# A change to a kernel

A Trainium2 kernel in Tile. Each change is traced through the code before it is run; then its result is given, and at the end why.

## The inputs

From the reference program:

~~~python
D_MODEL = 1024
BATCH = 1
SEQ = 256
DEPTH = 2
N_MIXERS = 4
D_FF = 2816
MEM_LEN = 256
X_HEADS = 4
X_HEAD_DIM = 128
X_WIDTH = X_HEADS * X_HEAD_DIM
POOL_WINDOWS = (2, 4, 8, 16)
POOL_GROUPS = len(POOL_WINDOWS)
POOL_GROUP_DIM = D_MODEL // POOL_GROUPS
DIFF_HEAD_DIM = 64
DIFF_HEADS = D_MODEL // (2 * DIFF_HEAD_DIM)
DIFF_QK = DIFF_HEADS * 2 * DIFF_HEAD_DIM
DIFF_V = DIFF_HEADS * 2 * DIFF_HEAD_DIM
Q_BLOCK = 128
MLSTM_HEADS = 4
MLSTM_HEAD_DIM = D_MODEL // MLSTM_HEADS
MLSTM_CONV = 4
MLSTM_CHUNK = 64
GLA_HEADS = 4
GLA_KEY_DIM = D_MODEL // 2 // GLA_HEADS
GLA_VALUE_DIM = D_MODEL // GLA_HEADS
GLA_GATE_RANK = 16
GLA_TAU = 16.0
GLA_CHUNK = 64
NORM_EPS = 1e-6
SUBLN_EPS = 1e-5
POOL_IN = D_MODEL + X_WIDTH
DIFF_IN = 2 * DIFF_QK + DIFF_V + X_WIDTH
MLSTM_IN = 4 * D_MODEL + 2 * MLSTM_HEADS + X_WIDTH
GLA_IN = 2 * GLA_HEADS * GLA_KEY_DIM + 2 * D_MODEL + GLA_GATE_RANK + X_WIDTH
MIX_OUT = D_MODEL + X_WIDTH
DEPTH_2 = 1
N_MEM = 256
NEG_INF = -1e30
def setup_inputs(seed=0):
    out = dict(first_inputs(seed))
    for name, value in second_inputs(seed + 1).items():
        if name != "x":
            out[name + "_2"] = value
    return out
def setup_inputs(seed=0):
    import zlib
    import numpy as np
    out = dict(_drawn_inputs(seed))
    spreads = {}
    factors = {'mem_norm_g': 5.274, 'diff_norm_g': 3.784}
    for name, (base, spread) in spreads.items():
        noise = np.random.default_rng([zlib.crc32(name.encode()), seed]).standard_normal(out[name].shape)
        drawn = base * np.exp(spread * noise) if base else spread * noise
        out[name] = __import__('jax').numpy.asarray(drawn.astype(out[name].dtype))
    for name, factor in factors.items():
        out[name] = (out[name] * factor).astype(out[name].dtype)
    return out
~~~

## The kernel

This version passes the check below. Parts that the changes do not touch are left out, as marked.

~~~python
import heapq
import math
from contextlib import ExitStack
import numpy as np
import concourse.bass as bass
import concourse.bacc as _bacc
import concourse.tile as _tile
from concourse import mybir
from concourse.bass_utils import run_bass_kernel_spmd as _run
F32 = mybir.dt.float32
FR = mybir.dt.float32r
AF = mybir.ActivationFunctionType
OP = mybir.AluOpType
AX = mybir.AxisListType
P = 128
D = 1024
S = 256
DFF = 2816
NF = DFF // P
EPS = 1e-6
SUB_EPS = 1e-5
LAM_INIT = 0.8 - 0.6 * math.exp(-0.3 * 1)
TOK = (slice(0, 128), slice(128, 256))
BOTH = slice(0, 256)
class Operand:
    def __init__(self, slots, per=2):
        self.slots, self.per = slots, per
        self.done = set()
    def get(self, k, h, cols):
        return self.slots[k // self.per][:, k % self.per, h, cols]
    def both(self, k):
        return self.slots[k // self.per][:, k % self.per].rearrange("p h n -> p (h n)")
    def mark(self, ks, ts=(0, 1)):
        self.done.update((k, t) for k in ks for t in ts)
    def has(self, ks, ts=(0, 1)):
        return all((k, t) in self.done for k in ks for t in ts)
class Entries:
    def __init__(self, op):
        self.op = op
    def __setitem__(self, k, slot):
        self.op.slots[k // 2] = slot
        self.op.mark((k, k + 1))
def stream_order():
    def ffn(i, tail, head=HEAD):
        seq, done = [], 0
        for f in range(NF):
            seq.append((f"up{i}", f))
            while f >= head and done < NF // 2 - tail and 2 * done + 3 <= f:
                seq.append((f"down{i}", done))
                done += 1
        return seq + [(f"down{i}", j) for j in range(done, NF // 2)]
    run = lambda name, *idx: [(name, i) for i in idx]
    out = ffn(0, TAIL)
    out += run("kv0", 0, 1, 2, 3) + run("pool_w_in", 4, 5, 0, 1, 2, 3) + run("pool_w_group", 0)
    out += run("pool_w_out", 4, 5, 0, 1, 2, 3)
    out += run("kv1", 0) + ffn(1, TAIL) + run("kv1", 1) + ffn(2, TAIL)
    out += run("kv1", 2, 3) + run("diff_w_in", 8, 9, 10, 11, 12, 13, 0, 4, 1, 5, 2, 6, 3, 7)
    out += run("diff_w_out", 4, 5, 0, 1, 2, 3)
    out += ffn(3, TAIL, 4)
    out += run("w_in", 6, 7, 0, 1, 2, 3, 8, 9, 4, 5, 10, 11) + run("w_out", 0, 1, 2, 3)
    out += run("w_ckv", 0, 1, 2, 3) + run("w_cq", 0, 1, 2, 3) + run("w_ckv", 4, 5, 6, 7) + run("w_co", 0, 1, 2, 3)
    out += ffn(4, TAIL, 4)
    return out
HEAD = 2
TAIL = 3
LEAD = 4
DIFF_DELAY = 8.0
SEG = ((0, slice(0, 128)), (1, slice(128, 384)))
class Net:
    def __init__(self, ctx, tc, A, out):
        self.tc, self.nc, self.A, self.out = tc, tc.nc, A, out
        pool = lambda name, bufs, **kw: ctx.enter_context(tc.tile_pool(name=name, bufs=bufs, **kw))
        self.const = pool("const", 1)
        self.raws = pool("raws", 3)
        self.wsp = pool("wsp", 2 * LEAD)
        self.act = pool("act", 18)
        self.rows = pool("rows", 4)
# ... lines 78 to 81 left out
        self.clock = 0.0
        self.pending, self.seq, self.polling = [], 0, False
        self.order = stream_order()
        self.ready, self.n_load, self.n_raw, self.n_used = [], 0, 0, 0
        self.raw_tiles = []
    def defer(self, dt, fn):
        self.seq += 1
        heapq.heappush(self.pending, (self.clock + dt, self.seq, fn))
    def tick(self, us):
        self.clock += us
        if self.polling:
            return
        self.polling = True
        while self.pending and self.pending[0][0] <= self.clock:
            heapq.heappop(self.pending)[2]()
        self.polling = False
    def until(self, cond):
        polling, self.polling = self.polling, True
        while not cond():
            heapq.heappop(self.pending)[2]()
        self.polling = polling
    def aslot(self, shape=(P, 2, 2, 256)):
        return self.act.tile(list(shape), FR, name="aslot", tag="act")
    def operand(self, n):
        return Operand([self.aslot() for _ in range(n // 2)])
    def row(self, shape=(P, D)):
        return self.rows.tile(list(shape), F32, name="row", tag="row")
    def hrow(self, shape):
        return self.hrows.tile(list(shape), F32, name="hrow", tag="hrow")
    def sm(self, n):
        return self.small.tile([P, n], F32, name="sm", tag="sm")
    def bank(self):
        return self.pmm.tile([P, 512], F32, name="mm", tag="mm")
    def abank(self):
        return self.pacc.tile([P, 512], F32, name="acc", tag="acc")
    def advance(self, want):
        while self.n_load < min(want, len(self.order)):
            while self.n_raw < min(self.n_load + 3, len(self.order)):
                name, idx = self.order[self.n_raw]
                raw = self.raws.tile([P, 2048], F32, name="raw")
                self.nc.sync.dma_start(raw, self.A[name][idx])
                self.raw_tiles.append(raw)
                self.n_raw += 1
            raw = self.raw_tiles.pop(0)
            halves = []
            for i in range(2):
                src = raw[:, i * 1024:(i + 1) * 1024]
                wh = self.wsp.tile([P, 1024], FR, name="wh")
                wl = self.wsp.tile([P, 1024], FR, name="wl")
                self.nc.scalar.activation(wh, src, AF.Copy)
                self.nc.vector.tensor_tensor(wl, src, wh.bitcast(F32), op=OP.subtract)
                halves.append((wh, wl))
            self.ready.append(halves)
            self.n_load += 1
    def load(self, name, idx):
        assert self.order[self.n_used] == (name, idx), (self.order[self.n_used], name, idx)
        self.n_used += 1
        self.advance(self.n_used)
        return self.ready.pop(0)
    def mms(self, jobs, opened=False):
        n = len(jobs)
        for i, (ps, l, r) in enumerate(jobs):
            self.nc.tensor.matmul(ps, l, r, start=(i == 0 and not opened), stop=(i == n - 1), skip_group_check=True)
            self.tick(max(0.107, ps.shape[-1] / 2400.0))
    @staticmethod
    def three(ps, lh, ll, rh, rl):
        return [(ps, lh, rh), (ps, lh, rl), (ps, ll, rh)]
    def ws(self, halves, x, combined=True):
        self.until(lambda: x.has(range(8)))
        out = []
        for m in range(2):
            ps = self.bank()
            jobs = []
            for k in range(8):
                wh, wl = halves[k // 4]
                c = slice((k % 4) * 256 + m * 128, (k % 4) * 256 + m * 128 + 128)
                jobs += [(ps, wh[:, c], x.both(k)), (ps[:, 256:512], wl[:, c], x.get(k, 0, BOTH))]
            self.mms(jobs)
            out.append(self.combine(ps) if combined else ps)
        return out
    def combine(self, ps, dst=None):
        t = self.hrow([P, 256]) if dst is None else dst
        self.nc.scalar.copy(t, ps[:, 256:512])
        self.nc.vector.tensor_tensor(t, ps[:, 0:256], t, op=OP.add)
        return t
    def rows_proj(self, name, i0, x, sink):
        hv = [self.load(name, i0), self.load(name, i0 + 1)]
        for t in range(2):
            self.until(lambda: x.has(range(8), (t,)))
            ps = self.bank()
            jobs = []
            for k in range(8):
                wh, wl = hv[k // 4][(k % 4) // 2]
                c = slice((k % 2) * 512, (k % 2) * 512 + 512)
                jobs += self.three(ps, x.get(k, 0, TOK[t]), x.get(k, 1, TOK[t]), wh[:, c], wl[:, c])
            self.mms(jobs)
            sink(ps, t)
    def down(self, accs, halves, x, j, t, last):
        ks = (2 * j, 2 * j + 1)
        self.until(lambda: x.has(ks, (t,)))
        jobs = []
        for i, k in enumerate(ks):
            wh, wl = halves[i]
            xh, xl = x.get(k, 0, TOK[t]), x.get(k, 1, TOK[t])
            jobs += [(n, l, w) for l, w in ((xh, wh), (xh, wl), (xl, wh)) for n in range(2)]
        if last:
            jobs.sort(key=lambda job: job[0])
        for i, (n, l, w) in enumerate(jobs):
            st = (t, n) not in accs
            if st:
                accs[t, n] = self.abank()
            self.nc.tensor.matmul(accs[t, n], l, w[:, n * 512:(n + 1) * 512], start=st,
                                  stop=last and i in (5, 11), skip_group_check=True)
            self.tick(0.213)
    def split(self, src, hi, lo, scale=None):
        nc = self.nc
        if scale is None:
            nc.scalar.activation(hi, src, AF.Copy)
            nc.vector.tensor_tensor(lo, src, hi.bitcast(F32), op=OP.subtract)
        else:
            nc.scalar.activation(hi, src, AF.Copy, scale=scale)
            nc.vector.scalar_tensor_tensor(lo, src, scale, hi.bitcast(F32), op0=OP.mult, op1=OP.subtract)
    def gain(self, src):
        g = self.row()
        self.nc.sync.dma_start(g, src.partition_broadcast(P))
        return g
    def rstd(self, ms, n):
        rs = self.sm(n)
        half = self.mhalf if n == 1 else self.mhalf.to_broadcast([P, n])
        self.nc.gpsimd.tensor_tensor(rs, ms, half, op=OP.pow)
        return rs
    def meansq(self, src, junk):
        nc = self.nc
        ss = self.sm(2)
        for i in range(2):
            nc.scalar.activation(junk[i], src[i], AF.Square, scale=1.0 / 32.0, accum_out=ss[:, i:i + 1])
        ms = self.sm(1)
        nc.vector.scalar_tensor_tensor(ms, ss[:, 0:1], EPS, ss[:, 1:2], op0=OP.add, op1=OP.add)
        return self.rstd(ms, 1)
    def transpose_rows(self, y, dst, t, n, k0=0, scale=None):
        nc = self.nc
        for b in range(0, n, 4):
            ps = self.bank()
            m = min(4, n - b)
            for j in range(m):
                nc.tensor.transpose(ps[:, j * 128:(j + 1) * 128], y[:, (b + j) * 128:(b + j + 1) * 128], self.ident)
            self.tick(0.107 * m)
            for j in range(0, m, 2):
                s = dst.slots[(k0 + b + j) // 2]
                src = ps[:, j * 128:(j + 2) * 128].rearrange("p (k n) -> p k n", k=2)
                sc = scale(b + j) if callable(scale) else scale
                self.split(src, s[:, :, 0, TOK[t]], s[:, :, 1, TOK[t]], sc)
        dst.mark(range(k0, k0 + n), (t,))
    def norm_T(self, x, g, dst, t, delay=5.0):
        nc = self.nc
        y = self.row()
        yh = (y[:, 0:512], y[:, 512:1024])
        xh = (x[:, 0:512], x[:, 512:1024])
        rs = self.meansq(xh, yh)
        for i in range(2):
            nc.vector.scalar_tensor_tensor(yh[i], xh[i], rs, g[:, i * 512:(i + 1) * 512], op0=OP.mult, op1=OP.mult)
        self.defer(delay, lambda: self.transpose_rows(y, dst, t, 8))
    def resid(self, t, factor, accs):
        for n in range(2):
            c = slice(n * 512, n * 512 + 512)
            self.nc.vector.scalar_tensor_tensor(self.X[t][:, c], accs[t, n], factor, self.X[t][:, c],
                                                op0=OP.mult, op1=OP.add)
# ... lines 249 to 262 left out
    def consts(self):
        nc, c = self.nc, self.const
        self.ident = c.tile([P, P], F32, name="ident")
        nc.gpsimd.memset(self.ident, 0.0)
        nc.gpsimd.affine_select(out=self.ident, in_=self.ident, compare_op=OP.not_equal, fill=1.0, base=0,
                                pattern=[[-1, P]], channel_multiplier=1)
        self.mhalf = c.tile([P, 1], F32, name="mhalf")
        nc.gpsimd.memset(self.mhalf, -0.5)
    def late_consts(self):
        nc, c = self.nc, self.const
        self.identr = c.tile([P, P], FR, name="identr")
        nc.scalar.activation(self.identr, self.ident, AF.Copy)
        for name in ("dist", "mask"):
            raw = self.hrow([P, 384])
            nc.sync.dma_start(raw, self.A["c_" + name])
            t = c.tile([P, 384], FR, name=name)
            nc.scalar.activation(t, raw, AF.Copy)
            setattr(self, name, t)
        self.rope = c.tile([P, 2, 160], F32, name="rope")
        nc.sync.dma_start(self.rope, self.A["c_rope"])
        self.cnt = c.tile([P, 64], F32, name="cnt")
        nc.sync.dma_start(self.cnt, self.A["c_cnt"])
        self.pscale = c.tile([P, 8], F32, name="pscale")
        nc.sync.dma_start(self.pscale, self.A["pool_scale"])
        dg = c.tile([P, 1], F32, name="dg")
        nc.sync.dma_start(dg, self.A["diff_norm_g"])
        self.dgain = c.tile([P, 1], F32, name="dgain")
        nc.vector.tensor_scalar(self.dgain, dg, 1.0 - LAM_INIT, None, op0=OP.mult)
        lp = self.hrow([P, 4, 64])
        nc.sync.dma_start(lp.rearrange("p a d -> p (a d)"), self.A["diff_lambda"].partition_broadcast(P))
        pr = self.hrow([P, 2, 64])
        for i in range(2):
            nc.vector.tensor_tensor(pr[:, i], lp[:, 2 * i], lp[:, 2 * i + 1], op=OP.mult)
        self.lsum = c.tile([P, 2], F32, name="lsum")
        nc.vector.tensor_reduce(self.lsum, pr, axis=AX.X, op=OP.add)
    def lam(self):
        nc = self.nc
        ex = self.sm(2)
        nc.scalar.activation(ex, self.lsum, AF.Exp)
        self.neglam = self.const.tile([P, 1], F32, name="neglam")
        nc.vector.tensor_tensor(self.neglam, ex[:, 1:2], ex[:, 0:1], op=OP.subtract)
        nc.vector.tensor_scalar(self.neglam, self.neglam, -LAM_INIT, None, op0=OP.add)
    def mem_norm(self, src, g_src):
        dst = self.operand(8)
        g = self.gain(g_src)
        for t in range(2):
            m = self.row()
            self.nc.sync.dma_start(m, src[TOK[t]])
            self.norm_T(m, g, dst, t)
        return dst
    def proj_T(self, name, i, x, dst, k0, scale=None):
        s = self.aslot()
        for m, y in enumerate(self.ws(self.load(name, i), x)):
            self.split(y, s[:, m, 0], s[:, m, 1], scale)
        assert len(dst.slots) == k0 // 2
        dst.slots.append(s)
        dst.mark((k0, k0 + 1))
    def values(self, name, i0, blocks, x, out):
        for n, b in enumerate(blocks):
            def sink(ps, t, b=b):
                s = self.aslot([P, 2, 512])
                self.split(ps, s[:, 0], s[:, 1])
                out[t, b] = s
            self.rows_proj(name, i0 + 2 * n, x, sink)
        return out
    def ffn(self, i, x, head=HEAD):
        nc = self.nc
        up, dn = f"up{i}", f"down{i}"
        hid = Operand([])
        accs = {}
        hv = [self.load(up, f) for f in range(head)]
        for f in range(0, head, 2):
            hid.slots.append(self.aslot())
        for t in range(2):
            self.until(lambda: x.has(range(8), (t,)))
            for f0 in range(0, head, 2):
                ps = self.bank()
                jobs = []
                for f in range(2):
                    for k in range(8):
                        wh, wl = hv[f0 + f][k // 4]
                        c = slice((k % 4) * 256, (k % 4) * 256 + 256)
                        jobs += self.three(ps[:, f * 256:(f + 1) * 256], x.get(k, 0, TOK[t]), x.get(k, 1, TOK[t]),
                                           wh[:, c], wl[:, c])
                self.mms(jobs)
                g, h = self.hrow([P, 2, P]), self.hrow([P, 2, P])
                p4 = ps.rearrange("p (f a n) -> p f a n", f=2, a=2)
                nc.scalar.activation(g, p4[:, :, 0], AF.Silu)
                nc.vector.tensor_tensor(h, g, p4[:, :, 1], op=OP.mult)
                self.defer(1.5, lambda h=h, t=t, f0=f0: self.transpose_rows(h.rearrange("p f n -> p (f n)"), hid, t,
                                                                            2, f0))
        nd, done = NF // 2, 0
        for f in range(head, NF):
            ps = self.ws(self.load(up, f), x)
            if f % 2 == 0:
                hid.slots.append(self.aslot())
            g, h = self.hrow([P, 256]), self.hrow([P, 256])
            nc.scalar.activation(g, ps[0], AF.Silu)
            nc.vector.tensor_tensor(h, g, ps[1], op=OP.mult)
            s = hid.slots[f // 2]
            self.split(h, s[:, f % 2, 0], s[:, f % 2, 1])
            hid.mark((f,))
            while done < nd - TAIL and 2 * done + 3 <= f:
                hd = self.load(dn, done)
                for t in range(2):
                    self.down(accs, hd, hid, done, t, False)
                done += 1
        tv = [(j, self.load(dn, j)) for j in range(done, nd)]
        def tail(t):
            for j, h in tv:
                self.down(accs, h, hid, j, t, j == nd - 1)
        return tail, accs
    def outproj(self, name, x, order, n_tail):
        accs = {}
        head, rest = order[:len(order) - n_tail], order[len(order) - n_tail:]
        for j in head:
            hd = self.load(name, j)
            for t in range(2):
                self.down(accs, hd, x, j, t, False)
        tv = [(j, self.load(name, j)) for j in rest]
        def tail(t):
            for j, h in tv:
                self.down(accs, h, x, j, t, j == rest[-1])
        return tail, accs
    def attn(self, q, k, nk, nd, value, served, dst, d0, delay=6.0):
        nc = self.nc
        H = 4
        pT = {}
        def rest(t, p):
            for b in range(0, H, 2):
                ps = self.bank()
# ... lines 394 to 445 left out
    def pool_group(self, ps, g):
# ... lines 447 to 453 left out
        for i in range(g + 1):
            d = 1 << i
            lo = 16 - (w - 2 * d)
            nxt = self.row([P, 2, 272])
            nc.vector.tensor_tensor(nxt[:, :, lo:272], cur[:, :, lo:272], cur[:, :, lo - d:272 - d], op=OP.add)
            cur = nxt
# ... lines 460 to 462 left out
        pl = self.hrow([P, 2, 256])
        nc.vector.scalar_tensor_tensor(pl, cur[:, :, 16:272], 1.0 / w, u[:, :, 16:272], op0=OP.mult, op1=OP.subtract)
        s = self.aslot()
        self.split(pl, s[:, :, 0], s[:, :, 1])
        return s
    def pool_mixer(self, h, kT, v):
        x = Operand({})
        xq = Operand([])
        for i in range(2):
            self.proj_T("pool_w_in", 4 + i, h, xq, 2 * i, 128 ** -0.5)
        xo = Entries(x)
        self.attn(xq, kT, 1, 1, lambda m, hh, j, l: v[m, 0][:, l, hh * 128:(hh + 1) * 128], lambda: True, xo, 8)
        pooled = []
        for g in range(4):
            pooled.append(self.pool_group(self.ws(self.load("pool_w_in", g), h, False), g))
        hv = self.load("pool_w_group", 0)
        def group(g):
            s = self.aslot()
            pg = Operand([pooled[g]])
            for m in range(2):
                ps = self.bank()
                jobs = []
                for c in range(2):
                    w0 = ((g % 2) * 2 + c) * 256 + m * 128
                    wh, wl = hv[g // 2]
                    jobs += [(ps, wh[:, w0:w0 + 128], pg.both(c)),
                             (ps[:, 256:512], wl[:, w0:w0 + 128], pg.get(c, 0, BOTH))]
                self.mms(jobs)
                self.split(self.combine(ps), s[:, m, 0], s[:, m, 1], self.pscale[:, 2 * g + m:2 * g + m + 1])
            xo[2 * g] = s
        group(0)
        group(1)
        group(2)
        self.defer(4.0, lambda: group(3))
        return self.outproj("pool_w_out", x, [4, 5, 0, 1, 2, 3], 3)
    def causal_softmax(self, ps):
        nc = self.nc
        e = self.hrow([P, 384])
        nm, su, r = self.sm(2), self.sm(2), self.sm(2)
        for t, sl in SEG:
            nc.vector.tensor_reduce(nm[:, t:t + 1], ps[:, sl], axis=AX.X, op=OP.max, negate=True)
            nc.scalar.activation(e[:, sl], ps[:, sl], AF.Exp, bias=nm[:, t:t + 1], accum_out=su[:, t:t + 1])
        nc.vector.reciprocal(r, su)
        return e, r
    def head_scores(self, ps, bias, q, k, idx, c):
        rs = slice(64 * c, 64 * c + 64)
        self.mms([(ps[:, 0:384], bias[0], bias[1])])
        for t, (o0, n) in ((0, (0, 128)), (1, (128, 256))):
            qh, ql = (q.slots[idx // 2][rs, idx % 2, l, TOK[t]] for l in range(2))
            kh, kl = (k.slots[idx // 2][rs, idx % 2, l, 0:n] for l in range(2))
            self.mms(self.three(ps[:, o0:o0 + n], qh, ql, kh, kl), opened=True)
    def causal_T(self, w):
        ps = self.bank()
        for b in range(3):
            self.nc.tensor.transpose(ps[:, b * 128:(b + 1) * 128], w[:, b * 128:(b + 1) * 128], self.ident)
        self.tick(0.321)
        s = self.aslot([P, 2, 384])
        self.split(ps[:, 0:384], s[:, 0], s[:, 1])
        return s
    def head_norm(self, ob, eps):
        nc = self.nc
        o4 = ob.rearrange("p (a d) -> p a d", a=4)
        sq = self.hrow([P, 4, 128])
        nc.scalar.activation(sq, o4, AF.Square, scale=128 ** -0.5)
        ss = self.sm(4)
        nc.vector.tensor_reduce(ss, sq, axis=AX.X, op=OP.add)
        nc.vector.tensor_scalar(ss, ss, eps, None, op0=OP.add)
        rs = self.rstd(ss, 4)
        on = self.hrow([P, 4, 128])
        nc.vector.tensor_tensor(on, o4, rs[:, :, None].to_broadcast([P, 4, 128]), op=OP.mult)
        return on
    def diff_scores(self, j, q, k, v, xo):
        nc = self.nc
        rows = []
        for hh in range(2):
            h = 2 * j + hh
            slope = self.hrows.tile([P, P], FR, name="slope", tag="slope", bufs=2)
# ... lines 540 to 551 left out
            rows.append(e0)
        def rest():
            wT = [self.causal_T(w) for w in rows]
            self.defer(1.5, lambda: pv(wT))
        def pv(wT):
# ... lines 557 to 569 left out
            self.defer(4.0, lambda: fin(on))
        def fin(on):
            s = self.aslot()
            ps = self.bank()
            for a in range(4):
                nc.tensor.transpose(ps[:, a * 128:(a + 1) * 128], on[:, a], self.ident)
            self.tick(0.428)
            for t in range(2):
                self.split(ps[:, t * 256:(t + 1) * 256].rearrange("p (h n) -> p h n", h=2), s[:, :, 0, TOK[t]],
                           s[:, :, 1, TOK[t]], self.dgain)
            xo[2 * j] = s
        self.defer(DIFF_DELAY, rest)
    def diff_mixer(self, h, kT, mv):
        v = self.values("diff_w_in", 8, (0, 1), h, {})
        x = Operand({})
        xo = Entries(x)
# ... lines 586 to 596 left out
    def rotate(self, x, cos, sin, dims):
        nc = self.nc
        half = dims // 2
        v = x.rearrange("p (h d) -> p h d", d=64)[:, :, 0:dims]
        xc, xs = self.hrow([P, 8, dims]), self.hrow([P, 8, dims])
        nc.vector.tensor_tensor(xc, v, cos[:, None, :].to_broadcast([P, 8, dims]), op=OP.mult)
        nc.vector.tensor_tensor(xs, v, sin[:, None, :].to_broadcast([P, 8, dims]), op=OP.mult)
        nc.vector.tensor_tensor(v[:, :, 0:half], xc[:, :, 0:half], xs[:, :, half:dims], op=OP.add)
        nc.vector.tensor_tensor(v[:, :, half:dims], xc[:, :, half:dims], xs[:, :, 0:half], op=OP.add)
    def rope_proj(self, i0, h, cos, sin, dims, scale, delay):
        dst = self.operand(4)
        def sink(ps, t):
            y = self.hrow([P, 512])
            self.nc.scalar.copy(y, ps)
            self.rotate(y, self.rope[:, t, cos], self.rope[:, t, sin], dims)
            self.defer(delay, lambda: self.transpose_rows(y, dst, t, 4, 0, scale))
        self.rows_proj("w_in", i0, h, sink)
        return dst
    def moba_scores(self, j, q, k, v, mo):
        nc = self.nc
        rows = []
        for c in range(2):
            ps = self.abank()
            self.head_scores(ps, (self.identr, self.mask), q, k, j, c)
            e, r = self.causal_softmax(ps)
            for t, sl in SEG:
                nc.vector.tensor_scalar(e[:, sl], e[:, sl], r[:, t:t + 1], None, op0=OP.mult)
            rows.append(e)
        def rest():
            for c in range(2):
                pT = self.causal_T(rows[c])
                self.defer(1.2, lambda c=c, pT=pT: pv(c, pT))
        def pv(c, pT):
            ob = self.bank()
            vc = slice(j * 128, (j + 1) * 128)
            for kt, src, o in ((0, slice(0, 256), ob[:, 0:256]), (1, slice(256, 384), ob[:, 128:256])):
                vt = v[kt, 0]
                self.mms(self.three(o, vt[:, 0, vc], vt[:, 1, vc], pT[:, 0, src], pT[:, 1, src]), opened=kt == 1)
            rs = slice(64 * c, 64 * c + 64)
            s = mo.slots[j // 2]
            self.split(ob[rs, 0:256], s[rs, j % 2, 0], s[rs, j % 2, 1])
            self.moba_parts += 1
            if c == 1:
                mo.mark((j,))
        return rest
    def block2_mixer(self, h):
        nc = self.nc
        sl = lambda a, n: slice(a, a + n)
        x = Operand({})
        xo = Entries(x)
        rqk = self.rope_proj(6, h, sl(32, 64), sl(96, 64), 64, lambda a: 0.125 if a else None, 3.0)
        q = self.rope_proj(0, h, sl(0, 16), sl(16, 16), 16, 0.125, 2.0)
        k = self.rope_proj(2, h, sl(0, 16), sl(16, 16), 16, None, 2.0)
        self.until(lambda: rqk.has(range(4)))
        dec = self.row([P, 4, 256])
        nc.sync.dma_start(dec.rearrange("p h n -> p (h n)"), self.A["c_decay"])
        AT = []
        for hd in range(4):
            rs = slice(64 * (hd % 2), 64 * (hd % 2) + 64)
            ps = self.abank()
            for kt, c0, o in ((0, 0, ps[:, 0:256]), (1, 128, ps[:, 256:384])):
                qh, ql = (rqk.slots[0][rs, hd // 2, l, c0:256] for l in range(2))
                kh, kl = (rqk.slots[1][rs, hd // 2, l, TOK[kt]] for l in range(2))
                self.mms(self.three(o, kh, kl, qh, ql), opened=kt == 1)
            a = self.hrow([P, 384])
            nc.vector.tensor_tensor(a[:, 0:256], ps[:, 0:256], dec[:, hd], op=OP.mult)
            nc.vector.tensor_tensor(a[:, 256:384], ps[:, 256:384], dec[:, hd, 0:128], op=OP.mult)
            s = self.aslot([P, 2, 384])
            self.split(a, s[:, 0], s[:, 1])
            AT.append(s)
        mo, ro = Operand([self.aslot() for _ in range(2)]), self.operand(4)
        rv, mv, on = {}, {}, {}
        self.values("w_in", 8, (0,), h, rv)
        def ret_out(t):
            ob = self.bank()
            for hd in range(4):
                vc = slice(hd * 128, (hd + 1) * 128)
                jobs = []
                for kt in range(t + 1):
                    a = (128 * t) if kt == 0 else 256
                    jobs += self.three(ob[:, vc], AT[hd][:, 0, a:a + 128], AT[hd][:, 1, a:a + 128],
                                       rv[kt, 0][:, 0, vc], rv[kt, 0][:, 1, vc])
                self.mms(jobs, opened=hd > 0)
            on[t] = self.head_norm(ob, EPS)
        self.until(lambda: q.has(range(4)) and k.has(range(4)))
        self.moba_parts = 0
        rest = [self.moba_scores(j, q, k, mv, mo) for j in range(2)]
        self.defer(1.5, lambda: ret_out(0))
        self.defer(3.0, lambda: ret_out(1))
        self.defer(5.0, lambda: rest.append(self.moba_scores(2, q, k, mv, mo)))
        self.defer(7.0, lambda: rest.append(self.moba_scores(3, q, k, mv, mo)))
        self.values("w_in", 4, (0,), h, mv)
        self.until(lambda: len(rest) == 4)
        for j in range(4):
            self.defer(1.0 + 3.0 * j, rest[j])
        def sink_g(ps, t):
            gate = self.hrow([P, 512])
            nc.scalar.activation(gate, ps, AF.Silu)
            yf = on[t].rearrange("p h d -> p (h d)")
            nc.vector.tensor_tensor(yf, yf, gate, op=OP.mult)
            self.defer(3.0, lambda: self.transpose_rows(yf, ro, t, 4))
        self.rows_proj("w_in", 10, h, sink_g)
        y = Operand(mo.slots + ro.slots)
        y.has = lambda ks, ts=(0, 1): all((mo if kk < 4 else ro).has((kk % 4,), ts) for kk in ks)
        return self.outproj("w_out", y, [0, 1, 2, 3], 4)
    def cross(self, h, kT, mT):
        q = Operand([])
        for i in range(4):
            self.proj_T("w_cq", i, h, q, 2 * i, 256 ** -0.5)
        v = {}
        x = Operand({})
        value = lambda m, hh, j, l: v[m, hh // 2][:, l, (hh % 2) * 256 + j * 128:(hh % 2) * 256 + j * 128 + 128]
        self.attn(q, kT, 2, 2, value, lambda: len(v) == 4, Entries(x), 0, delay=12.0)
        self.values("w_ckv", 4, (0, 1), mT, v)
        return self.outproj("w_co", x, [0, 1, 2, 3], 4)
    def program(self):
        nc, A = self.nc, self.A
        self.X = [self.const.tile([P, D], F32, name=f"X{t}") for t in range(2)]
        for t in range(2):
            nc.sync.dma_start(self.X[t], A["x"][TOK[t]])
        self.consts()
        def boundary(tail, accs, post, g_src, delay=6.0):
            g = self.gain(g_src)
            dst = self.operand(8)
            for t in range(2):
                tail(t)
                post(t, accs)
                self.norm_T(self.X[t], g, dst, t, delay)
            return dst
        half = lambda t, a: self.resid(t, 0.5, a)
        full = lambda t, a: self.resid(t, 1.0, a)
        g = self.gain(A["norm_g"][0])
        x = self.operand(8)
        for t in range(2):
            self.norm_T(self.X[t], g, x, t)
        tail, accs = self.ffn(0, x)
        self.late_consts()
        mT = self.mem_norm(A["mem"], A["mem_norm_g"])
        x = boundary(tail, accs, half, A["norm_g"][1])
        self.until(lambda: mT.has(range(8)))
        kT = Operand([])
        for i in range(2):
            self.proj_T("kv0", i, mT, kT, 2 * i)
        v = self.values("kv0", 2, (0,), mT, {})
        tail, accs = self.pool_mixer(x, kT, v)
        x = boundary(tail, accs, full, A["norm_g"][2])
        kT = Operand([])
        self.proj_T("kv1", 0, mT, kT, 0)
        tail, accs = self.ffn(1, x)
        x = boundary(tail, accs, half, A["norm_g"][3])
        self.proj_T("kv1", 1, mT, kT, 2)
        tail, accs = self.ffn(2, x)
        x = boundary(tail, accs, half, A["norm_g"][4])
        v = self.values("kv1", 2, (0,), mT, {})
        tail, accs = self.diff_mixer(x, kT, v)
        x = boundary(tail, accs, full, A["norm_g"][5])
        tail, accs = self.ffn(3, x, 4)
        def fin(t, accs):
            self.resid(t, 0.5, accs)
            y = self.row()
            xt = self.X[t]
            rs = self.meansq((xt[:, 0:512], xt[:, 512:1024]), (y[:, 0:512], y[:, 512:1024]))
            nc.vector.scalar_tensor_tensor(xt, xt, rs, gf, op0=OP.mult, op1=OP.mult)
        gf = self.gain(A["final_norm_g"])
        x = boundary(tail, accs, fin, A["g_pre_mix"], 10.0)
        tail, accs = self.block2_mixer(x)
        mT = self.mem_norm(A["mem_2"], A["g_mem"])
        gp = self.gain(A["g_post_mix"])
        x = boundary(tail, accs, lambda t, a: self.resid_norm(t, gp, a), A["g_pre_cross"], 10.0)
        self.until(lambda: mT.has(range(8)))
        kT = Operand([])
        for i in range(4):
            self.proj_T("w_ckv", i, mT, kT, 2 * i)
# ... lines 770 to 774 left out
        for t in range(2):
            tail(t)
            self.resid_norm(t, gp3, accs)
            nc.sync.dma_start(self.out[TOK[t]], self.X[t])
def _stationary(w, cols=None):
    n = w.shape[1] // 256
    return np.ascontiguousarray(w.reshape(8, P, n, 256).transpose(2, 1, 0, 3)).reshape(n, P, 2048)
def _gate_up(w):
    return np.ascontiguousarray(w.reshape(8, P, 2, NF, P).transpose(3, 1, 0, 2, 4)).reshape(NF, P, 2048)
def _down(w):
    n = w.shape[0] // 256
    return np.ascontiguousarray(w.reshape(n, 2, P, D).transpose(0, 2, 1, 3)).reshape(n, P, 2048)
def _rows(w):
    n = w.shape[1] // 512
    return np.ascontiguousarray(w.reshape(2, 4, P, n, 512).transpose(3, 0, 2, 1, 4)).reshape(2 * n, P, 2048)
def _cat(*a):
    return np.concatenate(a, axis=0)
def _tables():
# ... lines 793 to 815 left out
    dec = np.where(df >= 0, np.exp(lg[None, :, None] * np.maximum(df, 0)), 0.0).astype(f).reshape(P, 1024)
    c = np.ascontiguousarray
    return {"c_dist": c(dist), "c_mask": c(mask), "c_rope": c(rope), "c_cnt": c(cnt), "c_decay": c(dec)}
def kernel(**inputs):
    a = {k: np.asarray(v) for k, v in inputs.items()}
    c = np.ascontiguousarray
    ins = {"x": c(a["x"][0]), "mem": c(a["mem"][0]), "mem_2": c(a["mem_2"][0]),
           "norm_g": c(a["norm_g"].reshape(6, D)), "mem_norm_g": a["mem_norm_g"], "final_norm_g": a["final_norm_g"],
           "pool_scale": c(a["pool_scale"].reshape(8, P).T), "diff_norm_g": c(a["diff_norm_g"].reshape(P, 1)),
           "diff_lambda": c(a["diff_lambda"].reshape(256))}
# ... lines 826 to 840 left out
    ins["diff_w_out"] = _down(a["diff_w_out"][0])
    ins["w_in"] = _rows(a["w_in_2"][0])
    ins["w_out"] = _down(a["w_out_2"][0])
    ins["w_cq"] = _stationary(a["w_cq_2"][0])
    ckv = a["w_ckv_2"][0]
    ins["w_ckv"] = _cat(_stationary(ckv[:, :1024]), _rows(ckv[:, 1024:]))
    ins["w_co"] = _down(a["w_co_2"][0])
    ins.update(_tables())
    nc = _bacc.Bacc("TRN2", target_bir_lowering=False, num_devices=1)
    A = {k: nc.dram_tensor(k, v.shape, mybir.dt.from_np(v.dtype), kind="ExternalInput").ap() for k, v in ins.items()}
    out = nc.dram_tensor("out", [S, D], F32, kind="ExternalOutput").ap()
    with _tile.TileContext(nc) as tc:
        with ExitStack() as ctx:
            Net(ctx, tc, A, out).program()
    res = _run(nc, [ins], core_ids=[0])
    return res.results[0]["out"].reshape(1, S, D)
~~~

## The check

Each version is built for the chip and then run in the instruction-level simulator with its race detector on. The run must end, and the outputs must be finite and agree with the reference within bounds. A version can fail by a data race, a semaphore race, a deadlock, NaN or inf, wrong values, a read of memory that it has not written, or a refusal by the build. The simulator fills memory that was never written with NaN and refuses most reads of bytes that still belong to an earlier tile. Tile gives a tile its slot at its first write; tiles of one tag take their slots in the order in which the code first writes them, while other ready work may be reordered; a deadlock over slots is found when the kernel is built.

## Change 1, to the kernel above

~~~diff
--- before.py
+++ after.py
@@ -64,6 +64,10 @@
 HEAD = 2
 TAIL = 3
 LEAD = 4
+HALF_GAP = 1.0
+REFILL = 1.5
+REFILL_GAP = 2.4
+MANUAL = True
 DIFF_DELAY = 8.0
 SEG = ((0, slice(0, 128)), (1, slice(128, 384)))
 class Net:
@@ -96,9 +100,11 @@
             heapq.heappop(self.pending)[2]()
         self.polling = False
     def until(self, cond):
+        while not cond():
+            self.step()
+    def step(self):
         polling, self.polling = self.polling, True
-        while not cond():
-            heapq.heappop(self.pending)[2]()
+        heapq.heappop(self.pending)[2]()
         self.polling = polling
     def aslot(self, shape=(P, 2, 2, 256)):
         return self.act.tile(list(shape), FR, name="aslot", tag="act")
@@ -114,30 +120,39 @@
         return self.pmm.tile([P, 512], F32, name="mm", tag="mm")
     def abank(self):
         return self.pacc.tile([P, 512], F32, name="acc", tag="acc")
-    def advance(self, want):
-        while self.n_load < min(want, len(self.order)):
-            while self.n_raw < min(self.n_load + 3, len(self.order)):
-                name, idx = self.order[self.n_raw]
-                raw = self.raws.tile([P, 2048], F32, name="raw")
-                self.nc.sync.dma_start(raw, self.A[name][idx])
-                self.raw_tiles.append(raw)
-                self.n_raw += 1
-            raw = self.raw_tiles.pop(0)
-            halves = []
-            for i in range(2):
-                src = raw[:, i * 1024:(i + 1) * 1024]
-                wh = self.wsp.tile([P, 1024], FR, name="wh")
-                wl = self.wsp.tile([P, 1024], FR, name="wl")
-                self.nc.scalar.activation(wh, src, AF.Copy)
-                self.nc.vector.tensor_tensor(wl, src, wh.bitcast(F32), op=OP.subtract)
-                halves.append((wh, wl))
-            self.ready.append(halves)
-            self.n_load += 1
+    def convert(self):
+        while self.n_raw < min(self.n_load + 3, len(self.order)):
+            name, idx = self.order[self.n_raw]
+            raw = self.raws.tile([P, 2048], F32, name="raw")
+            self.nc.sync.dma_start(raw, self.A[name][idx])
+            self.raw_tiles.append(raw)
+            self.n_raw += 1
+        if self.n_load == len(self.order):
+            return
+        raw = self.raw_tiles.pop(0)
+        halves = []
+        self.n_load += 1
+        self.ready.append(halves)
+        def half(i):
+            src = raw[:, i * 1024:(i + 1) * 1024]
+            wh = self.wsp.tile([P, 1024], FR, name="wh")
+            wl = self.wsp.tile([P, 1024], FR, name="wl")
+            self.nc.scalar.activation(wh, src, AF.Copy)
+            self.nc.vector.tensor_tensor(wl, src, wh.bitcast(F32), op=OP.subtract)
+            halves.append((wh, wl))
+        half(0)
+        self.defer(HALF_GAP, lambda: half(1))
     def load(self, name, idx):
         assert self.order[self.n_used] == (name, idx), (self.order[self.n_used], name, idx)
         self.n_used += 1
-        self.advance(self.n_used)
-        return self.ready.pop(0)
+        while not self.ready:
+            self.step()
+        h = self.ready.pop(0)
+        self.until(lambda: len(h) == 2)
+        return h
+    def release(self, n=1):
+        for i in range(n):
+            self.defer(REFILL + i * REFILL_GAP, self.convert)
     def mms(self, jobs, opened=False):
         n = len(jobs)
         for i, (ps, l, r) in enumerate(jobs):
@@ -158,6 +173,7 @@
                 jobs += [(ps, wh[:, c], x.both(k)), (ps[:, 256:512], wl[:, c], x.get(k, 0, BOTH))]
             self.mms(jobs)
             out.append(self.combine(ps) if combined else ps)
+        self.release()
         return out
     def combine(self, ps, dst=None):
         t = self.hrow([P, 256]) if dst is None else dst
@@ -175,6 +191,8 @@
                 c = slice((k % 2) * 512, (k % 2) * 512 + 512)
                 jobs += self.three(ps, x.get(k, 0, TOK[t]), x.get(k, 1, TOK[t]), wh[:, c], wl[:, c])
             self.mms(jobs)
+            if t:
+                self.release(2)
             sink(ps, t)
     def down(self, accs, halves, x, j, t, last):
         ks = (2 * j, 2 * j + 1)
@@ -193,6 +211,8 @@
             self.nc.tensor.matmul(accs[t, n], l, w[:, n * 512:(n + 1) * 512], start=st,
                                   stop=last and i in (5, 11), skip_group_check=True)
             self.tick(0.213)
+        if t:
+            self.release()
     def split(self, src, hi, lo, scale=None):
         nc = self.nc
         if scale is None:
@@ -345,6 +365,8 @@
                         jobs += self.three(ps[:, f * 256:(f + 1) * 256], x.get(k, 0, TOK[t]), x.get(k, 1, TOK[t]),
                                            wh[:, c], wl[:, c])
                 self.mms(jobs)
+                if t:
+                    self.release(2)
                 g, h = self.hrow([P, 2, P]), self.hrow([P, 2, P])
                 p4 = ps.rearrange("p (f a n) -> p f a n", f=2, a=2)
                 nc.scalar.activation(g, p4[:, :, 0], AF.Silu)
@@ -490,6 +512,8 @@
                 self.mms(jobs)
                 self.split(self.combine(ps), s[:, m, 0], s[:, m, 1], self.pscale[:, 2 * g + m:2 * g + m + 1])
             xo[2 * g] = s
+            if g == 3:
+                self.release()
         group(0)
         group(1)
         group(2)
@@ -712,8 +736,9 @@
     def program(self):
         nc, A = self.nc, self.A
         self.X = [self.const.tile([P, D], F32, name=f"X{t}") for t in range(2)]
-        for t in range(2):
-            nc.sync.dma_start(self.X[t], A["x"][TOK[t]])
+        nc.sync.dma_start(self.X[0], A["x"][TOK[0]])
+        g = self.gain(A["norm_g"][0])
+        nc.sync.dma_start(self.X[1], A["x"][TOK[1]])
         self.consts()
         def boundary(tail, accs, post, g_src, delay=6.0):
             g = self.gain(g_src)
@@ -725,10 +750,12 @@
             return dst
         half = lambda t, a: self.resid(t, 0.5, a)
         full = lambda t, a: self.resid(t, 1.0, a)
-        g = self.gain(A["norm_g"][0])
         x = self.operand(8)
-        for t in range(2):
-            self.norm_T(self.X[t], g, x, t)
+        self.norm_T(self.X[0], g, x, 0)
+        self.convert()
+        self.norm_T(self.X[1], g, x, 1)
+        for i in range(1, LEAD):
+            self.convert()
         tail, accs = self.ffn(0, x)
         self.late_consts()
         mT = self.mem_norm(A["mem"], A["mem_norm_g"])
@@ -851,6 +878,8 @@
     out = nc.dram_tensor("out", [S, D], F32, kind="ExternalOutput").ap()
     with _tile.TileContext(nc) as tc:
         with ExitStack() as ctx:
+            if MANUAL:
+                ctx.enter_context(tc.manual_schedule())
             Net(ctx, tc, A, out).program()
     res = _run(nc, [ins], core_ids=[0])
     return res.results[0]["out"].reshape(1, S, D)
~~~

### Trace

**Step 1. The hunks in order.**
- Constants: `HALF_GAP`, `REFILL`, `REFILL_GAP` and `MANUAL` are added; `LEAD` stays 4.
- `until` is split into `until` and `step`; this touches the `pending` heap.
- `advance` becomes `convert`. It touches tag `raw` (pool `raws`, 3 buffers) and tags `wh` and `wl` (pool `wsp`, `2 * LEAD` = 8 buffers each). The second half of a block is now deferred.
- `load` takes from `ready` and steps until two halves exist; `release` defers a `convert`.
- `ws`, `rows_proj`, `down`, the `ffn` head and `group` gain calls to `release`.
- `program`: the gain row's load moves between the two X loads, and four `convert` calls surround the second `norm_T`.
- `kernel`: `tc.manual_schedule()` is entered.

**Step 2. `until` and `step`.** `step` saves `polling`, sets it, pops one item, then restores it. The condition now runs with the outer `polling` value, but none of the printed conditions ticks. Nested calls restore their own saved value. This closes at `self.polling = polling`.

**Step 3. `convert`, first trip.** At the start `n_raw` = 0 and `n_load` = 0. `while self.n_raw < min(self.n_load + 3, len(self.order))` runs for 0, 1 and 2, so three DMAs write raw0, raw1 and raw2. The three buffers of `raws` are then all taken. `raw_tiles.pop(0)` gives raw0, and `n_load` becomes 1. `half(0)` reads columns 0 to 1023 of raw0. `self.defer(HALF_GAP, lambda: half(1))` leaves the read of columns 1024 to 2047 for clock 1.0; that read is not yet in the program.

The old loop emitted both halves before it raised `n_load`, so a raw tile had its last reader before the DMA three blocks later was written. The new code raises `n_load` with one reader outstanding. The question is whether the deferred half can land behind the next raw load.

**Step 4. Does the clock move between the startup converts?** The sequence in `program` is `norm_T(X[0])`, `convert()`, `norm_T(X[1])`, then `for i in range(1, LEAD): self.convert()`. Only `tick` pops on time, and only `until`, `load` or `step` pops by force. `norm_T` calls `row`, `meansq`, `rstd`, vector work and `defer`; none of them ticks. `transpose_rows`, which ticks, is itself deferred by 5.0. `consts` and `gain` do not tick. The clock therefore stays at 0.0 and no `half(1)` is emitted through all four converts.

**Step 5. The remaining startup trips.**
- Convert 1: `n_load` = 1, so the bound is 4. `raw` 3 gets its DMA, then `half(0)` of raw1.
- Convert 2: the bound is 5. The DMA of raw4, then `half(0)` of raw2.
- Convert 3: the bound is 6. The DMA of raw5, then `half(0)` of raw3, which reads raw3.

After these, `ffn(0, x)` calls `load`. `ready` holds four lists of length one. `self.until(lambda: len(h) == 2)` pops the earliest item, the one due at 1.0 with the lowest sequence number: `half(1)` of raw0.

The code order on ScalarE, counting only conversions, is raw0 half 0, raw1 half 0, raw2 half 0, raw3 half 0, raw0 half 1.

**Step 6. Slots of `raw`.** Raw3 is the fourth tile of a tag with three buffers. Raw0, raw1 and raw2 each still have a `half(1)` reader to come, so none can be released before that reader. The earliest possible release is raw0's, after its `half(1)`. The waits are then:
- the DMA of raw3 waits for the release of raw0;
- the release of raw0 waits for `half(1)` of raw0;
- `half(1)` of raw0 stands behind `half(0)` of raw3, in code order and on ScalarE;
- `half(0)` of raw3 waits for the DMA of raw3.

This is a closed cycle.

**Step 7. Could reordering open it?** With `manual_schedule`, whose name suggests that the written order is kept, ScalarE would meet raw3's half first. The Trainium skill's PSUM page says the ScalarE queue is strict FIFO, so a blocked activation holds back the later one. If reordering were still allowed, `wh` would be the obstacle: tiles of one tag are first written in code order, and raw3's first `wh` precedes raw0's second `wh`. `wl` on VectorE has the same order. Eight buffers of `wh` are enough for these five tiles, so it is order that binds here, not space. The cycle stands either way.

**Step 8. Could the manual mode give raw3 the old bytes instead?** That would place raw0's second half as a read of bytes handed to another tile. The printed code has no release call on raw0, and a Tile release depends on all accessors of the tile, so the slot wait is the expected behaviour. Some doubt remains because the inside of `manual_schedule` is not printed.

**Step 9. Remaining hunks, briefly.** `rows_proj` releases two blocks after t = 1, and the `ffn` head releases each pair after its last use. `down` releases after t = 1, so a tail of three or four held blocks fits four converted ahead. In the pool mixer, `group(3)` is due 4.0 later, while the first `down` pair costs 24 × 0.213 = 5.1, so it runs before the first output release. The count of converts closes: four plus one per block used. Later, converts from `release(2)` are 2.4 apart against a half gap of 1.0, which normally lets `half(1)` come first in the heap.

**Step 10. X and gain.** X[0], the gain row and X[1] are written by DMA before their readers under the same names. `self.row` has four buffers, and the gain and two `y` rows use three. This closes.

**Step 11. Left-out lines.** Parts of `__init__`, `attn`, `diff_mixer` and others are not printed; the cycle needs only printed lines, `pool("raws", 3)` among them.

**Step 12. Weighing.** The cycle over raw0 and raw3 arises in the first four converts on every schedule, before any FFN matmul. No other fault was found ahead of it. The forecast is a deadlock over slots, met at build; a refused stale read is the lesser alternative.

Verdict before the run: it deadlocks (chance of passing: 4 in 100).

### Result

The version deadlocked.

~~~text
DeadlockException: Deadlock detected!
Tile raw_131 (needed by I-132, InstDMACopy from kernel.py::127) is waiting for a slot of tag 'raw' (without tag= or offset=, a tile's tag is its name) of pool 'raws' (bufs=3); all of that tag's slots are held by raw_111, raw_113, raw_115.
If the tiles on a line above must be live at the same time, raise bufs= for their tag or give some of them another tag.
  line 879, in kernel: with _tile.TileContext(nc) as tc:
~~~

## Trying a fix

Steps 3 to 6 found this: raw_131 is their raw3, and raw_111, raw_113, raw_115 are raw0 to raw2, filling bufs=3. A repair must emit the previous block's second half before any new raw load; doing so inside `convert` also covers overdue refills.

~~~diff
--- before.py
+++ after.py
@@ -89,4 +89,5 @@
         self.ready, self.n_load, self.n_raw, self.n_used = [], 0, 0, 0
         self.raw_tiles = []
+        self.finish = lambda: None
     def defer(self, dt, fn):
         self.seq += 1
@@ -122,4 +123,5 @@
         return self.pacc.tile([P, 512], F32, name="acc", tag="acc")
     def convert(self):
+        self.finish()
         while self.n_raw < min(self.n_load + 3, len(self.order)):
             name, idx = self.order[self.n_raw]
@@ -141,6 +143,10 @@
             self.nc.vector.tensor_tensor(wl, src, wh.bitcast(F32), op=OP.subtract)
             halves.append((wh, wl))
+        def second():
+            if len(halves) == 1:
+                half(1)
         half(0)
-        self.defer(HALF_GAP, lambda: half(1))
+        self.finish = second
+        self.defer(HALF_GAP, second)
     def load(self, name, idx):
         assert self.order[self.n_used] == (name, idx), (self.order[self.n_used], name, idx)
~~~

Each new raw load now follows both readers of the block three earlier, so three buffers suffice. The length test keeps a half from being emitted twice. The four startup blocks write exactly eight `wh` and eight `wl` tiles, and later ones follow a release. The remaining risk is a slot cycle elsewhere under the manual order, or a deferred item in left-out lines popped early by `load`. Chance of passing: 77 in 100.

The patched version deadlocked.

~~~text
DeadlockException: Deadlock detected!
Tile raw_10834 (needed by I-10835, InstDMACopy from kernel.py::129) is waiting for a slot of tag 'raw' (without tag= or offset=, a tile's tag is its name) of pool 'raws' (bufs=3); all of that tag's slots are held by raw_10524, raw_10588, raw_10801.
Tile mm_10794 (needed by I-10795, InstMatmult from kernel.py::547) is waiting for a slot of tag 'mm' (without tag= or offset=, a tile's tag is its name) of pool 'pmm' (bufs=4); all of that tag's slots are held by mm_10583, mm_10753, mm_10781, mm_10787.
Tile hrow_10724 (needed by I-10729, InstActivation from kernel.py::534) is waiting for a slot of tag 'hrow' (without tag= or offset=, a tile's tag is its name) of pool 'hrows' (bufs=8); all of that tag's slots are held by hrow_10530, hrow_10549, hrow_10572, hrow_10618, hrow_10657, hrow_10667, hrow_10686, hrow_10705.
[cut]
~~~

### A second try, on top of the first

The startup fault is gone; it hid one in `block2_mixer`. The message, cut, shows `moba_scores` waiting for hrow_10724 and `causal_T` for mm_10794. Eight score rows stay live until the `rest` calls, beside both `on` tiles: ten against bufs=8. The transposes that free older rows are written later and need mm banks. Bank mm_10583, likely the value projection's, is copied out by a `split` that ScalarE meets only after the blocked exponential into hrow_10724; the conversions freeing raw slots queue behind too. Change 1's `manual_schedule` set this off by keeping that order. A repair must write row-freeing transposes before the last scores. Running `rest[0]` before `moba_scores(3, ...)` keeps at most eight rows live without another buffer.

~~~diff
--- before.py
+++ after.py
@@ -715,9 +715,10 @@
         self.defer(3.0, lambda: ret_out(1))
         self.defer(5.0, lambda: rest.append(self.moba_scores(2, q, k, mv, mo)))
-        self.defer(7.0, lambda: rest.append(self.moba_scores(3, q, k, mv, mo)))
         self.values("w_in", 4, (0,), h, mv)
-        self.until(lambda: len(rest) == 4)
-        for j in range(4):
-            self.defer(1.0 + 3.0 * j, rest[j])
+        self.until(lambda: len(rest) == 3)
+        rest[0]()
+        rest.append(self.moba_scores(3, q, k, mv, mo))
+        for j in range(1, 4):
+            self.defer(3.0 * j - 2.0, rest[j])
         def sink_g(ps, t):
             gate = self.hrow([P, 512])
~~~

Three score pairs and two `on` tiles make eight rows; `rest[0]` frees two before the last pair takes them. `rest[1]`, due 1.0 later, frees two more before the first gate, which follows 24 matmuls of 0.213. The `act` count stays within 18. The count has no spare row, and a further slot cycle in the cross block, whose `attn` is left out, could still show. Chance of passing: 66 in 100.

The patched version passed the check.

The run confirms that both slot cycles are gone at build and that the values hold in the simulator; the version was not run on a chip. The patch cures the faults. It gives up the half gap for three startup blocks and moves the last `moba_scores` out of the value projection. Both tries say what a repair "must" do, which is too strong: the message itself names more buffers or another tag as a way out, and neither was tried. The second message gives line numbers and no functions; that lines 534 and 547 were reached from `block2_mixer` is read from the code, and the pass after a patch to that function alone bears it out. That `manual_schedule` set off the second cycle is an inference: no run of the changed kernel had it off, nor was the second patch run alone.

## Why change 1 failed

A Tile slot is released only after all accessors of its tile, so its last read must not stand behind work that needs the slot. That rule comes from the language. In the original kernel `advance` emitted both halves before it raised `n_load`. The second fault is the same rule on tag `hrow`: the transposes that free score rows must be reachable before the rows that take their slots.

On a chip. The build stops while the instructions are being ordered, so no program exists and nothing reaches a chip.

The trace in hindsight. The forecast was right. Steps 3 to 7 decided it. Step 3 is loose in one clause: where `n_load` is raised both readers are still outstanding, and one is left when `convert` returns. The message settles the doubt of step 8: the fourth tile waits for a slot. Step 7 drew the meaning of `manual_schedule` from its name, but also argued from the first-write order of `wh`, which does not depend on it. Steps 9 to 11 did not count the `hrow` tiles of `block2_mixer`, where the first try then stopped. The patched version passes with the printed releases of step 9 unchanged.

To carry over. When a change defers part of the reads of a buffered tile, check that the last read does not stand behind work that waits for the load that reuses its slot, above all in a startup burst where nothing advances the deferral clock. Emitting the read before that load is a sure way, not the only one. When it also changes the scheduling mode, recount the live tiles of each tag in written order.
